# A change to a kernel

A Trainium2 kernel in raw Bass. Each change is traced through the code before it is run; then its result is given, and at the end why.

## The inputs

From the reference program:

~~~python
D_MODEL = 1024
BATCH = 1
SEQ = 256
DEPTH = 1
RET_HEADS = 4
RET_DK = 256
RET_DV = 512
RET_CHUNK = 128
RET_QK_W = RET_HEADS * RET_DK
RET_V_W = RET_HEADS * RET_DV
ATT_GROUPS = ((128, 1), (512, 4), (2048, 16))
N_ATT_GROUPS = len(ATT_GROUPS)
ATT_HEADS_PER_GROUP = 4
ATT_HEAD_DIM = 128
ATT_GROUP_W = ATT_HEADS_PER_GROUP * ATT_HEAD_DIM
N_ATT_HEADS = N_ATT_GROUPS * ATT_HEADS_PER_GROUP
REL_BUCKETS = 32
REL_MAX_DIST = 2048
D_FF = 4 * D_MODEL
N_BRANCHES = 2
RMS_EPS = 1e-6
GN_EPS = 1e-5
ROPE_BASE = 10000.0
IN_SIZES = ([RET_QK_W, RET_QK_W, RET_V_W, RET_V_W]
            + [ATT_GROUP_W] * (3 * N_ATT_GROUPS)
            + [D_MODEL] * N_BRANCHES)
IN_COLS = sum(IN_SIZES)
IN_OFFSETS = [sum(IN_SIZES[:i + 1]) for i in range(len(IN_SIZES) - 1)]
DEPTH_2 = 2
MLA_HEADS = 8
MLA_NOPE = 64
MLA_ROPE = 32
MLA_V = 64
MLA_Q_RANK = 256
MLA_KV_RANK = 128
Q_BLOCK = 128
POS_MAX_OFFSET = 4096
MLSTM_HEADS = 4
MLSTM_DH = 64
MLSTM_CHUNK = 64
M_INIT = -1e30
TOP_K = 2
def setup_inputs(seed=0):
    out = dict(first_inputs(seed))
    for name, value in second_inputs(seed + 1).items():
        if name != "x":
            out[name + "_2"] = value
    return out
def setup_inputs(seed=0):
    import zlib
    import numpy as np
    out = dict(_drawn_inputs(seed))
    spreads = {}
    factors = {'norm1_g': 3.435,
     'ret_gn_g': 5.767,
     'ret_gn_b': 5.675,
     'norm2_g': 2.747,
     'mla_q_norm_2': 8.0,
     'mla_kv_norm_2': 8.0,
     'mlstm_norm_2': 8.0,
     'ssd_conv_b_2': 8.0,
     'ssd_d_2': 8.0,
     'ssd_norm_2': 6.902,
     'router_group_b_2': 8.0,
     'router_expert_b_2': 7.161}
    for name, (base, spread) in spreads.items():
        noise = np.random.default_rng([zlib.crc32(name.encode()), seed]).standard_normal(out[name].shape)
        drawn = base * np.exp(spread * noise) if base else spread * noise
        out[name] = __import__('jax').numpy.asarray(drawn.astype(out[name].dtype))
    for name, factor in factors.items():
        out[name] = (out[name] * factor).astype(out[name].dtype)
    return out
~~~

## The kernel

This version passes the check below. Parts that the changes do not touch are left out, as marked.

~~~python
from contextlib import ExitStack
import concourse.bass as bass
import numpy as np
from concourse import mybir
F32 = mybir.dt.float32
F32R = mybir.dt.float32r
I32 = mybir.dt.int32
ALU = mybir.AluOpType
ACT = mybir.ActivationFunctionType
AX = mybir.AxisListType
P = 128
S = 256
TOK = S // P
# ... lines 14 to 20 left out
BUCKETS, MAX_DIST = 32, 2048
FF_TILES = 4096 // NT
LAYERS = 2
MH, NOPE, ROPE, MV = 8, 64, 32, 64
QD = NOPE + ROPE
# ... lines 26 to 33 left out
ROW_B, ROW_LO = 32, 64
# ... lines 35 to 62 left out
N_POS2 = 3 * UP
L_OUT = L_REST + N_POS2
# ... lines 65 to 103 left out
HALVES = 2
# ... lines 105 to 130 left out
def program(nc, A):
    ctx = ExitStack()
    with ctx:
# ... lines 134 to 150 left out
        with nc.sbuf_tensor("arena", [P, 20480], F32) as arena:
# ... lines 152 to 158 left out
        AC = pb("AC", [P, 4, NT])
# ... lines 160 to 231 left out
        mmax_ready = sem("mmax_ready")
        meT_ready = sem("meT_ready")
        me_ready = sem("me_ready")
        lqk_T = sem("lqk_T")
        lqk_out = sem("lqk_out")
# ... lines 237 to 275 left out
        mo_out = sem("mo_out")
        mo_ready = sem("mo_ready")
# ... lines 278 to 327 left out
        HB = arena[:, 5120:7168].rearrange("p (t n) -> p t n", t=TOK)
        WK = 7168
# ... lines 330 to 349 left out
        me = arena[:, WK + 7192:WK + 8216].rearrange("p (b t s) -> p b t s", b=2, t=TOK)
        meT = arena[:, WK + 8216:WK + 9240].rearrange("p (b n) -> p b n", b=2)
        mmax, mnm, mden, mrden = sm[:, 64:80], sm[:, 80:96], sm[:, 96:112], sm[:, 112:128]
        lw = arena[:, WK + 3096:WK + 5144].rearrange("p (j t s) -> p j t s", j=4, t=TOK)
        lqkT = [HB[:, c // 2, 512 + c % 2 * S:512 + (c % 2 + 1) * S] for c in range(4)]
# ... lines 355 to 539 left out
        def _(act):
            def hi(n, k):
# ... lines 542 to 547 left out
                act.activation(w_hi[:, k % SLOTS, :], w_raw[:, raw, :], ACT.Copy).then_inc(hi_ready, 1)
# ... lines 549 to 551 left out
            def turn_hi(n, dst, c0, nch, free=None):
                for t in range(TOK):
# ... lines 554 to 556 left out
                    act.activation(dst[:, c0:c0 + nch, t * P:(t + 1) * P],
                                   T[:, t, 0:nch * P].rearrange("p (c n) -> p c n", n=P), ACT.Copy).then_inc(t_hi, 1)
# ... lines 559 to 571 left out
            def square(at, t, c):
                act.wait_ge(res_ready, at + HALVES * t + c + 1)
                act.activation(h_sb[:, t, c * NT:(c + 1) * NT], x_sb[:, t, c * NT:(c + 1) * NT], ACT.Square,
                               accum_out=ssq[:, HALVES * t + c:HALVES * t + c + 1]).then_inc(sumsq_ready, 1)
            def turn_hi_x(n, t):
                for b in range(2):
                    act.wait_ge(t_ready, n + b + 1)
                    act.activation(xT_hi[:, 4 * b:4 * b + 4, t * P:(t + 1) * P],
                                   T[:, b, :].rearrange("p (c n) -> p c n", n=P), ACT.Copy).then_inc(t_hi, 1)
# ... lines 581 to 589 left out
            def mod_rows(i):
                act.wait_ge(mod_sum, i + 1)
                v = ADA_ORDER[i]
                act.activation(mod[:, v * D:(v + 1) * D].rearrange("p (b n) -> p b n", b=2), G[:, :, :], ACT.Copy).then_inc(mod_out, 1)
# ... lines 594 to 599 left out
            for h in range(N_AH):
                act.wait_ge(bias_row, h + 1)
                act.activation(bias_vec[:, h, :], row_banks[h % len(row_banks)], ACT.Copy).then_inc(bias_rows_out, 1)
            act.wait_ge(x_loaded, 16)
            for t in range(TOK):
                i = act.activation(h_sb[:, t, :], x_sb[:, t, :], ACT.Square, accum_out=sm[:, 16 + t:17 + t])
# ... lines 606 to 611 left out
            act.activation(mod[:, v * D:v * D + NT], AC[:, 2, :], ACT.Copy).then_inc(shift_out, 1)
            act.wait_ge(mod_sum, 2)
            act.activation(mod[:, v * D + NT:(v + 1) * D], AC[:, 3, :], ACT.Copy).then_inc(mod_out, 1)
# ... lines 615 to 622 left out
            for j in range(N_RET_IN + 1):
                his(U_RET_IN + UP * (j + 1), U_RET_IN + UP * (j + 2))
                if 1 <= j <= 4:
                    for tk in range(TOK):
                        act.wait_ge(rqk_ready, 2 * (j - 1) + tk + 1)
                        act.activation(qkT[:, 4 * (j - 1):4 * j, tk * P:(tk + 1) * P],
                                       T[:, tk, :].rearrange("p (c n) -> p c n", n=P), ACT.Copy).then_inc(rqk_out, 1)
                if 6 <= j < 6 + RH:
                    h = j - 6
                    act.wait_ge(ro_ready, h + 1)
                    act.activation(tile(h), AC[:, 2:4, :], ACT.Copy).then_inc(ro_out, 1)
# ... lines 634 to 651 left out
            for p in range(-UP, N_POS):
                if p < N_POS - 1:
                    his(POS0 + p + SLOTS, POS0 + p + SLOTS + 1)
                if turn_at(p):
                    g, n = turn_at(p)
                    tk, qk = n // 2, n % 2
                    act.wait_ge(aqk_ready, n_turned + 1)
                    act.activation(aqkT[g % 2][:, 4 * qk:4 * qk + 4, tk * P:(tk + 1) * P],
                                   T[:, n % 2, :].rearrange("p (c n) -> p c n", n=P), ACT.Copy).then_inc(aqk_out, 1)
                    n_turned += 1
                k = head_at(p, 1)
                if k is not None:
# ... lines 664 to 666 left out
                    act.activation(a_e[:, k % 2, 0:P], scr[:, k % 2, 0:P], ACT.Exp, bias=anm[:, 2 * k:2 * k + 1],
                                   accum_out=aden[:, 2 * k:2 * k + 1])
                    act.activation(a_e[:, k % 2, P:384], scr[:, k % 2, P:384], ACT.Exp, bias=anm[:, 2 * k + 1:2 * k + 2],
                                   accum_out=aden[:, 2 * k + 1:2 * k + 2]).then_inc(ae_ready, 1)
                k = head_at(p, 5)
                if k is not None:
                    g, h = k // AH, k % AH
                    act.wait_ge(ao_ready, k + 1)
                    act.activation(tile(3 * g)[:, :, h * ADH:(h + 1) * ADH],
                                   AC[:, 3, 0:256].rearrange("p (t n) -> p t n", t=TOK), ACT.Copy).then_inc(ao_out, 1)
                    if k == N_AH - 1:
                        act.wait_ge(lse_diff, 1)
                        act.activation(afac, adiff, ACT.Exp).then_inc(lse_exp, 1)
# ... lines 680 to 726 left out
            act.activation(cosM, sm[:, 96:128].rearrange("p (t n) -> p t n", t=TOK), ACT.Sin).then_inc(trig_ready, 1)
            warm_root()
            his(U_LAYERS, U_LAYERS + 2)
            square(HALVES * TOK, 0, 0)
            square(HALVES * TOK, 0, 1)
            root(R_FINAL, var[0])
            for l in range(LAYERS):
                n = l * L_UNITS + U_LAYERS
                t = l * LT + T_LAYERS
                r = l * LR + R_LAYERS
                if l == 0:
                    his(2, SLOTS - 1, n)
                    square(HALVES * TOK, 1, 0)
                turn_hi_x(t + LT_X, 0)
                if l == 0:
                    square(HALVES * TOK, 1, 1)
                else:
                    his(SLOTS - 1, SLOTS, n)
                root(r, var[1])
                if l == 0:
                    his(SLOTS - 1, SLOTS, n)
                turn_hi_x(t + (LT_X + 2), 1)
                act.wait_ge(x_ready, HALVES * (l * TOK + TOK))
                act.dma_start(mod[:, 0:LN_ROWS], A["rows2"][l, 0:LN_ROWS].partition_broadcast(P))\
                   .then_inc(ln_rows_loaded, 16)
                his(SLOTS, 2 * SLOTS, n)
                act.wait_ge(g_free, l * LM + (G_CREDIT + M_LAYERS + 1))
                for tk in range(TOK):
                    act.activation(HB[:, tk, 0:256], P2[:, tk, 0:256], ACT.Square, accum_out=sm[:, 200 + tk:201 + tk])
                    i = act.activation(HB[:, tk, 256:384], P2[:, tk, 256:384], ACT.Square, accum_out=sm[:, 202 + tk:203 + tk])
                i.then_inc(mla_sumsq, 1)
                root(r + 1, sm[:, 200:204])
                act.wait_ge(sp_in, l + 1)
                act.wait_ge(rows_loaded, l * 32 + 32)
                act.activation(sp_e, sp_e, ACT.Exp)
                act.activation(ea, row2["a_log"], ACT.Exp).then_inc(sp_exp, 1)
                his(L_UKV, L_REST, n)
                turn_hi(t + LT_MLA, yT_hi, 0, 3)
                his(L_REST, L_REST + 2, n)
                for tk in range(TOK):
                    act.wait_ge(unit_used, done(n + L_UQ))
                    kv = (G if tk == 0 else T)[:, :, :].rearrange("p c (h d) -> p (c h) d", d=NOPE + MV)
                    act.activation(KF[:, tk, :].rearrange("p (h d) -> p h d", d=QD)[:, :, 0:NOPE], kv[:, :, 0:NOPE], ACT.Copy)
                    act.activation(V2[:, tk, :].rearrange("p (h d) -> p h d", d=MV), kv[:, :, NOPE:], ACT.Copy).then_inc(kv_out, 1)
                his(L_REST + 2, L_REST + SLOTS, n)
                def turned(m):
                    qk, tk, hg = m // 4, m // 2 % 2, m % 2
                    act.wait_ge(mqkT_ready, l * 8 + m + 1)
                    act.activation((mqT, mkT)[qk][0:QD, 4 * hg:4 * hg + 4, tk * P:(tk + 1) * P],
                                   T[0:QD, m % 2, :].rearrange("p (c n) -> p c n", n=P), ACT.Copy).then_inc(mqkT_out, 1)
                def to_xpad(m):
                    act.wait_ge(sx_T, l * 3 + m + 1)
                    if m < 2:
                        dst, src = xpad[:, 0:4, 2 + m * P:2 + (m + 1) * P], T[:, m, :].rearrange("p (c n) -> p c n", n=P)
                    else:
                        dst, src = xpad[:, 4:6, 2:2 + S], T[:, 0, :].rearrange("p (c n) -> p c n", n=S)
                    act.activation(dst, src, ACT.Copy).then_inc(sx_out, 1)
                def mla_eT(h):
                    act.wait_ge(meT_ready, l * MH + (h + 1))
# ... lines 786 to 795 stand in the diff
                    if p == 3:
                        for m in range(4, 8):
                            turned(m)
                    if p == 4:
                        to_xpad(0)
                        to_xpad(1)
                    if p == 5:
# ... lines 803 to 808 stand in the diff
                    if p == 6:
                        act.wait_ge(pad_ready, l + 1)
                        act.wait_ge(sx_out, l * 3 + 3)
                        for c in range(XBC_CH):
                            i = act.activation(xc[:, c, :], xpad[:, c, 0:S], ACT.Copy, scale=cv_w[:, c, 0:1])
                        i.then_inc(tap_out, 1)
# ... lines 815 to 837 stand in the diff
                act.wait_ge(conv_done, l + 1)
                for c in range(XBC_CH):
                    act.activation(xc[:, c, :], xc[:, c, :], ACT.Silu, bias=cv_b[:, c:c + 1])
                act.activation(P2[:, :, IN2["z"]:IN2["z"] + 256], P2[:, :, IN2["z"]:IN2["z"] + 256], ACT.Silu).then_inc(conv_act, 1)
                def lstm_weights(h):
                    for j in (2 * h, 2 * h + 1):
                        d = j % 2
                        act.wait_ge(lrow_ready, l * 8 + j + 1)
                        if h >= 2 and d == 0:
                            act.wait_ge(lnum_ready, l * LH + h - 1)
                        for st, a, b in spans(d):
                            i = act.activation(lw[:, j % 4, st, a:b], AC[:, d, st * S + a:st * S + b], ACT.Exp,
                                               bias=rows_p[:, st, ROW_B * d + h:ROW_B * d + h + 1])
                        i.then_inc(lexp_ready, 1)
                lstm_weights(0)
                act.wait_ge(sxt_T, l + 1)
                act.activation(XT, T[:, 0, :].rearrange("p (t n) -> p t n", t=TOK), ACT.Copy).then_inc(sxt_out, 1)
                for g in range(SG):
                    act.wait_ge(scb_ready, l * SG + g + 1)
                    act.activation(cbs[g], T[:, 1 - g, :], ACT.Copy).then_inc(scb_out, 1)
                def lstm_out(h):
                    act.wait_ge(lnum_ready, l * LH + h + 1)
                    act.activation(lnum[:, h, :, :, :], G[:, 0, 0:4 * (LDH + 1)].rearrange("p (t d n) -> p t d n", t=TOK, d=2), ACT.Copy).then_inc(lnum_out, 1)
                for h in range(LH):
                    if h >= 1:
                        lstm_weights(h)
                    for j in (2 * h, 2 * h + 1):
                        d = j % 2
                        c = d * SH + h
                        act.wait_ge(srow_ready, l * 8 + j + 1)
                        if h >= 2 and d == 0:
                            act.wait_ge(sy_ready, l * SH + h - 1)
                        for st, a, b in spans(d):
                            i = act.activation(sw[:, j % 4, st, a:b], (AC[:, 2, :], T[:, 1, :])[d][:, st * S + a:st * S + b], ACT.Exp,
                                               bias=ncs[:, st * 8 + c:st * 8 + c + 1])
                        i.then_inc(sexp_ready, 1)
                    if h == 0:
                        act.wait_ge(lfl_in, l + 1)
                        act.activation(lfloor, lfloor, ACT.Exp, scale=-1.0).then_inc(lfl_out, 1)
                    if h >= 1:
                        lstm_out(h - 1)
                    if h == 1:
                        his(L_OUT + SLOTS - 1, L_OUT + SLOTS, n)
                lstm_out(LH - 1)
                def gate_and_roots(q):
                    if q == 0:
                        act.wait_ge(g_free, l * LM + (G_CREDIT + M_LAYERS + N_IN2))
                        act.activation(P2[:, :, IN2["mo"]:IN2["mo"] + 256], P2[:, :, IN2["mo"]:IN2["mo"] + 256], ACT.Sigmoid).then_inc(lgate, 1)
                    if q == 1:
                        root(r + 2, sm[:, 64:72])
                        root(r + 3, sm[:, 72:76])
                    if q == 3:
                        root(r + 4, var[0])
                down_his(n, L_OUT, t + LT_OUT, 4, gate_and_roots, L_MOE)
                for tk in range(TOK):
                    if tk:
                        root(r + 4 + tk, var[tk])
                    turn_hi_x(t + (LT_X2 + 2 * tk), tk)
                for tk in range(TOK):
                    act.wait_ge(x2_ready, HALVES * (l * TOK + (tk + 1)))
                    act.activation(xk_hi[:, tk, :], x_sb[:, tk, :], ACT.Copy).then_inc(xk_ready, 1)
                def gathered(q):
                    act.wait_ge(t_ready, t + (LT_MOE + q + 1))
                    act.activation(xg_hi[:, 2 * q:2 * q + 2, :], AC[:, q, :].rearrange("p (c n) -> p c n", n=S), ACT.Copy).then_inc(t_hi, 1)
# ... lines 902 to 909 left out
                act.activation(rt_e, rt_e, ACT.Exp).then_inc(gexp_out, 1)
# ... lines 911 to 921 left out
                def visit_y_hi(v):
                    m = len(visit_tiles(v)) * 2 * P
                    act.wait_ge(t_ready, t + (LT_VISIT + v + 1))
                    act.activation(yT_hi[:, 0:m // P, 0:P], T[:, v % 2, 0:m].rearrange("p (c n) -> p c n", n=P), ACT.Copy).then_inc(t_hi, 1)
                def out_hi(i):
                    act.wait_ge(unit_used, n + done(down_unit(LAST_VISIT[i], 2)))
                    for b in range(2):
                        act.activation(xg_hi[:, 4 * b:4 * b + 4, i * P:(i + 1) * P], y_bank(i, b), ACT.Copy).then_inc(my_hi, 1)
                visit_silu(0)
                his(L_MOE + 2 * UP - 1, L_MOE + 2 * UP, n)
                for v in range(VISITS):
# ... lines 933 to 936 left out
                    if v == 0:
                        act.activation(hotT, T[:, 1, :].rearrange("p (g n) -> p g n", g=2), ACT.Copy)
# ... lines 939 to 952 left out
        def _(pe):
# ... lines 954 to 1088 left out
            def ret_turn(j):
                for tk in range(TOK):
                    n = 2 * j + tk
# ... lines 1092 to 1094 left out
                    for c in range(4):
                        i = pe.transpose(T[:, tk, c * P:(c + 1) * P], tile(j)[:, tk, c * P:(c + 1) * P], ident[:, :])
# ... lines 1097 to 1144 left out
            def att_qk_turn(g, n, n_turned, n_eT):
                tk, qk = n // 2, n % 2
# ... lines 1147 to 1151 left out
                for c in range(AH):
                    i = pe.transpose(T[:, n % 2, c * P:(c + 1) * P], tile(3 * g + qk)[:, tk, c * P:(c + 1) * P], ident[:, :])
# ... lines 1154 to 1233 left out
            for l in range(LAYERS):
# ... lines 1235 to 1248 left out
                    for b in range(2):
                        w = slice(b * NT, (b + 1) * NT)
                        i = mm3((G, T)[t][:, b, :], yT_hi[:, 2, t * P:(t + 1) * P], yT_lo[:, 2, t * P:(t + 1) * P],
                                w_hi[:, s, w], w_lo[:, s, w], True, True)
                i.then_inc(unit_used, 1)
                pe.wait_ge(g_free, m + 2)
                for c in range(2):
                    pe.wait_ge(lo_ready, n + (L_UQ + c + 1))
                    s = (L_UQ + c) % SLOTS
                    for t in range(TOK):
                        for b, (w0, w1) in enumerate(((0, NT), (NT, MH * QD))):
                            i = mm3(AC[:, 2 * t + b, 0:w1 - w0], yT_hi[:, c, t * P:(t + 1) * P], yT_lo[:, c, t * P:(t + 1) * P],
                                    w_hi[:, s, w0:w1], w_lo[:, s, w0:w1], c == 0, c == 1)
                    i.then_inc(unit_used, 1)
                def running_sums():
                    pe.wait_ge(cum_in, l + 1)
                    cum = AC[:, 3, 0:64].rearrange("p (k n) -> p k n", n=16)
                    pe.matmul(cum[:, 0, :], tri_f, cu[:, 0, :], start=True, stop=True)
                    pe.matmul(cum[:, 1, :], ones, cu[:, 0, :], start=True, stop=False)
                    pe.matmul(cum[:, 1, :], tri_f, cu[:, 1, :], start=False, stop=True)
                    pe.matmul(cum[:, 2, :], tri_b, cu[:, 0, :], start=True, stop=False)
                    pe.matmul(cum[:, 2, :], ones, cu[:, 1, :], start=False, stop=True)
                    pe.matmul(cum[:, 3, :], tri_b, cu[:, 1, :], start=True, stop=True).then_inc(cum_ready, 1)
                def mla_qk_turn(k):
                    qk, tk, hg = k // 4, k // 2 % 2, k % 2
                    pe.wait_ge((q_ready, kv_ready)[qk], l + 1)
                    if k >= 2:
                        pe.wait_ge(mqkT_out, l * 8 + (k - 1))
                    else:
                        pe.wait_ge(kv_out, l * TOK + TOK)
                    for c in range(4):
                        h = 4 * hg + c
                        i = pe.transpose(T[0:QD, k % 2, c * P:(c + 1) * P], (Q, KF)[qk][:, tk, h * QD:(h + 1) * QD], ident[:, :])
                    i.then_inc(mqkT_ready, 1)
                def conv_turn(k):
                    if k == 0:
                        pe.wait_ge(mqkT_out, l * 8 + 8)
                        pe.wait_ge(g_free, m + 3)
                    if k == 2:
                        pe.wait_ge(sx_out, l * 3 + 1)
                    for c in range(4):
                        t, ch = (k, c) if k < 2 else (c % 2, 4 + c // 2)
                        a = IN2["xbc"] + ch * P
                        i = pe.transpose(T[:, k % 2, c * P:(c + 1) * P], P2[:, t, a:a + P], ident[:, :])
                    i.then_inc(sx_T, 1)
                def mla_scores(h):
                    if h >= 1:
                        pe.wait_ge(me_ready, l * MH + h)
                    for t in range(TOK):
                        i = pe.matmul(AC[:, 2, t * S:(t + 1) * S], mqT[0:QD, h, t * P:(t + 1) * P], mkT[0:QD, h, :], start=True, stop=True)
                    i.then_inc(ms_ready, 1)
                def mla_turn(h):
                    pe.wait_ge(me_ready, l * MH + (h + 1))
                    if h >= 2:
                        pe.wait_ge(meT_out, l * MH + (h - 1))
                    for kt in range(TOK):
                        for t in range(TOK):
                            c = kt * TOK + t
                            i = pe.transpose(T[:, h % 2, c * P:(c + 1) * P], me[:, h % 2, t, kt * P:(kt + 1) * P], ident[:, :])
# ... lines 1308 to 1319 stand in the diff
                    for j in (2 * h, 2 * h + 1):
                        if j >= 2:
                            pe.wait_ge(lexp_ready, l * 8 + (j - 1))
                        row(AC[:, j % 2, :], j % 2 * LH + h, (mask_f, mask_b)[j % 2]).then_inc(lrow_ready, 1)
                def row(out, c, mask):
                    pe.matmul(out, sel_r[:, c:c + 1].to_broadcast([P, P]), rowT.unsqueeze(1).to_broadcast([P, TOK, S]), start=True, stop=False)
                    return pe.matmul(out.rearrange("p (q n) -> p q n", n=P)[:, 0:4:3, :], ident_r, mask.unsqueeze(1).to_broadcast([P, 2, P]),
                                     start=False, stop=True)
                def row_columns():
                    for t in range(TOK):
                        i = pe.transpose(G[:, 0, t * P:(t + 1) * P], mrow[:, t * P:(t + 1) * P], ident[:, :])
                    i.then_inc(mcol_ready, 1)
                def ssd_inputs():
                    pe.wait_ge(conv_act, l + 1)
                    pe.wait_ge(meT_out, l * MH + MH)
                    for t in range(TOK):
                        for c in range(2):
                            a = (t * 2 + c) * P
                            i = pe.transpose(T[:, 0, a:a + P], xc[:, c, t * P:(t + 1) * P], ident[:, :])
                    i.then_inc(sxt_T, 1)
                    for g in range(SG):
                        if g == 1:
                            pe.wait_ge(sxt_out, l + 1)
                        for st in range(TOK):
                            i = pe.matmul(T[:, 1 - g, st * S:(st + 1) * S], xc[:, 2 + g, st * P:(st + 1) * P], xc[:, 4 + g, :],
                                          start=True, stop=True)
                        i.then_inc(scb_ready, 1)
                for p in range(N_POS2 + 3):
                    if p == 0:
                        pe.wait_ge(kv_out, l * TOK + TOK)
                    if p == UP:
                        pe.wait_ge(q_out, l + 1)
                    if p == 2 * UP:
                        pe.wait_ge(g_free, m + 3)
                    if p < N_POS2 - 2:
                        up_unit(n, L_REST + p // UP * UP, p % UP, (G, AC, G)[p // UP])
                    elif p < N_POS2 + 2:
                        half = p - (N_POS2 - 2)
                        up_tile(n, L_REST + N_POS2 - UP, UP - 2 + half // TOK, half % TOK, G)
                    if p in (1, 2):
                        mla_qk_turn(2 * p - 2)
                        mla_qk_turn(2 * p - 1)
                    if p == 3:
                        for k in range(4, 8):
                            mla_qk_turn(k)
                    if p == 4:
                        pe.wait_ge(q_out, l + 1)
                        running_sums()
                        conv_turn(0)
                        conv_turn(1)
                    if p == 5:
                        conv_turn(2)
                        pe.wait_ge(sx_out, l * 3 + 2)
                        pe.wait_ge(rows_w, l + 1)
                        for t in range(TOK):
                            i = pe.transpose(T[:, 1, t * P:(t + 1) * P], rows_p[:, t, :], ident[:, :])
                        i.then_inc(rows_T, 1)
                    if 4 <= p < 4 + MH:
                        mla_scores(p - 4)
                    if 6 <= p < 6 + MH:
# ... lines 1380 to 1383 left out
                    if p == N_POS2 + 2:
                        pe.wait_ge(row_ready, l + 1)
                        pe.wait_ge(lqk_out, l * TOK + TOK)
                        mlstm_rows(0)
                        ssd_inputs()
                    if 7 <= p < 7 + MH:
                        mla_values(p - 7)
                    if p == 8:
                        pe.wait_ge(g_free, m + 4)
                        for t in range(TOK):
# ... lines 1394 to 1396 left out
                            i.then_inc(lqk_T, 1)
# ... lines 1398 to 1418 left out
                def lstm_products(h):
                    if h == 0:
                        pe.wait_ge(mo_out, l * MH + MH)
# ... lines 1422 to 1426 left out
                    for st in range(TOK):
                        i = pe.matmul((AC[:, 3, :], T[:, 0, :])[h % 2][:, st * S:(st + 1) * S], lqkT[2 + h // 2][a:a + LDH, st * P:(st + 1) * P],
                                      lqkT[h // 2][a:a + LDH, :], start=True, stop=True)
# ... lines 1430 to 1432 left out
                for h in range(LH + 1):
                    if h < LH:
                        if h == 0:
                            pe.wait_ge(me_ready, l * MH + MH)
# ... lines 1437 to 1453 left out
                down_pairs(n, L_OUT, tb + LT_OUT, lambda q: HB[:, :, q * 256:(q + 1) * 256], 4, heads_wait)
# ... lines 1455 to 1554 left out
        def _(dve):
# ... lines 1556 to 1576 left out
            def rstd(n, ap, scale, eps, meanwhile=None):
                dep()
                dve.tensor_scalar(ap, ap, scale, eps, ALU.mult, ALU.add).then_inc(var_ready, 1)
# ... lines 1580 to 1955 left out
            for l in range(LAYERS):
# ... lines 1957 to 1965 left out
                def in_tile(j):
                    k = L_IN + (j + 1) * UP if j < 2 else L_REST + (j - 1) * UP
                    read_tile(P2[:, :, j * NT:(j + 1) * NT], (G, AC, G, AC, G)[j], n + done(k))
                in_tile(0)
# ... lines 1970 to 1977 left out
                dve.scalar_tensor_tensor(sp_e, SI, -1.0, SI, ALU.mult, ALU.min).then_inc(sp_in, 1)
                dve.wait_ge(mla_sumsq, l + 1)
                dve.tensor_scalar(sm[:, 200:202], sm[:, 200:202], 1.0 / 256, 1e-6, ALU.mult, ALU.add)
                rstd(r + 1, sm[:, 202:204], 1.0 / 128, 1e-6)
                dve.reciprocal(sm[:, 200:202], sm[:, 200:202])
                dep()
                for t in range(TOK):
                    dve.scalar_tensor_tensor(P2[:, t, 0:256], P2[:, t, 0:256], sm[:, 200 + t:201 + t], row2["q_norm"], ALU.mult, ALU.mult)
                    i = dve.scalar_tensor_tensor(P2[:, t, 256:384], P2[:, t, 256:384], sm[:, 202 + t:203 + t], row2["kv_norm"], ALU.mult, ALU.mult)
                i.then_inc(cq_ready, 1)
                dve.wait_ge(lo_ready, n + L_UKV)
                unit_lo(n, L_UKV)
                lo(tb + LT_MLA, yT_hi, yT_lo, 0, 3)
                in_tile(1)
                for k in range(L_UQ, L_REST + 2):
                    unit_lo(n, k)
                dve.wait_ge(unit_used, n + done(L_REST))
                for t in range(TOK):
                    i = dve.tensor_copy(Q[:, t, :], AC_tok[:, t, 0:MH * QD])
                i.then_inc(q_out, 1)
                dep()
                qh = Q.rearrange("p t (h d) -> p t h d", d=QD)
                t1, t2 = [scr[:, b, 0:256].rearrange("p (t h n) -> p t h n", t=TOK, h=MH) for b in range(2)]
                hr = ROPE // 2
                rope(qh[:, :, :, NOPE:NOPE + hr], qh[:, :, :, NOPE + hr:QD], t1, t2,
                     *[v.unsqueeze(2).to_broadcast([P, TOK, MH, hr]) for v in (cosM, sinM)]).then_inc(q_ready, 1)
                unit_lo(n, L_REST + 2)
                dep()
                kr = P2[:, :, IN2["kr"]:IN2["kr"] + ROPE]
                rope(kr[:, :, 0:hr], kr[:, :, hr:ROPE], scr[:, 0, 0:32].rearrange("p (t n) -> p t n", t=TOK),
                     scr[:, 1, 0:32].rearrange("p (t n) -> p t n", t=TOK), cosM, sinM)
                dep()
                dve.wait_ge(kv_out, l * TOK + TOK)
                dve.tensor_copy(KF.rearrange("p t (h d) -> p t h d", d=QD)[:, :, :, NOPE:QD],
                                kr.unsqueeze(2).to_broadcast([P, TOK, MH, ROPE])).then_inc(kv_ready, 1)
                unit_lo(n, L_REST + 3)
                dve.wait_ge(sp_exp, l + 1)
                dve.tensor_scalar(w_sp, sp_e, 2.0, None, ALU.add)
                dep()
                dve.reciprocal(w_sp, w_sp)
                dep()
                dve.tensor_tensor(z_sp, sp_e, w_sp, ALU.mult)
                dep()
                dve.tensor_tensor(w_sp, z_sp, z_sp, ALU.mult)
                dep()
                dve.tensor_scalar(q_sp, w_sp, 1.0 / 17, 1.0 / 15, ALU.mult, ALU.add)
                dep()
                for k in (13, 11, 9, 7, 5, 3, 1):
                    dve.tensor_tensor(q_sp, q_sp, w_sp, ALU.mult)
                    dep()
                    dve.tensor_scalar(q_sp, q_sp, 1.0 / k, None, ALU.add)
                    if k == 5:
                        unit_lo(n, L_REST + 4)
                    dep()
                dve.scalar_tensor_tensor(q_sp, q_sp, 2.0, z_sp, ALU.mult, ALU.mult)
                dep()
                dve.scalar_tensor_tensor(SP, SI, 0.0, q_sp, ALU.max, ALU.add)
                dep()
# ... lines 2036 to 2041 stand in the diff
                                    AC[:, 3, 32 * d:32 * d + 32].rearrange("p (t k d h) -> p t k d h", t=TOK, k=2, d=2)[:, :, :, d, :])
                dep()
                for d in range(2):
# ... lines 2045 to 2051 stand in the diff
                    dep()
                    dve.tensor_scalar(mnm[:, 2 * h:2 * h + 2], mmax[:, 2 * h:2 * h + 2], -QD ** -0.5, None, ALU.mult).then_inc(mmax_ready, 1)
                def mla_out(h):
# ... lines 2055 to 2061 stand in the diff
                        dve.wait_ge(tap_out, l + 1)
                    for c in range(XBC_CH):
                        i = dve.scalar_tensor_tensor(xc[:, c, :], xpad[:, c, k:k + S], cv_w[:, c, k:k + 1], xc[:, c, :], ALU.mult, ALU.add)
                    return i
                def running_max(q):
                    src, dst = scan[q % 2], scan[(q + 1) % 2]
                    for at, shift in ((0, -(2 ** q)), (ROW_B, 2 ** q)):
                        i = dve.tensor_tensor(dst[at:at + 4, P:P + S], src[at:at + 4, P:P + S], src[at:at + 4, P + shift:P + shift + S], ALU.max)
                    if q == 7:
                        i.then_inc(scan_done, 1)
                    dep()
                scan_at = {6: (0, 1), 10: (2, 3), 11: (4,), 12: (5, 6, 7)}
                tap_at = {7: 1, 8: 2, 9: 3, 11: 4}
                def row_low():
                    dve.wait_ge(row_hi, l + 1)
                    dve.tensor_tensor(rowT[ROW_LO:P], mrow[0:ROW_LO], rowT[0:ROW_LO].bitcast(F32), ALU.subtract).then_inc(row_ready, 1)
                for p in range(4, N_POS2 + 4):
                    if p == 4:
# ... lines 2080 to 2085 stand in the diff
                        mla_max(p - 4)
                    if p == N_POS2 + 1:
                        dve.wait_ge(unit_used, n + done(L_REST + 3 * UP))
                        dve.tensor_copy(vaug[:, :, :, 0:LDH], G[:, :, 0:LH * LDH].rearrange("p t (h n) -> p t h n", h=LH))
                        dve.tensor_copy(P2[:, :, IN2["mo"]:IN2["mo"] + 256], G[:, :, LH * LDH:]).then_inc(g_free, 1)
                    if p in tap_at:
                        i = conv_tap(tap_at[p])
                        if tap_at[p] == CONV - 1:
                            i.then_inc(conv_done, 1)
                        dep()
                    if L_REST + p + 2 < L_OUT + SLOTS - 1:
                        unit_lo(n, L_REST + p + 2)
                    if p == 6:
# ... lines 2099 to 2106 stand in the diff
                    dve.tensor_tensor(xdt[:, :, d, :].rearrange("p t (h n) -> p t h n", h=SH), xh,
                                      SP[:, :, 8 + 4 * d:12 + 4 * d].unsqueeze(3).to_broadcast([P, TOK, SH, SP_]), ALU.mult)
                dve.wait_ge(mcol_ready, l + 1)
                col = G[:, 0, 0:TOK * P].rearrange("p (t n) -> p t n", t=TOK)
                for d in range(2):
                    i = dve.tensor_tensor(lfloor[:, :, :, d], col[:, :, ROW_B * d:ROW_B * d + 4].rearrange("p t h -> p h t"),
                                          cs[:, :, 4 * d:4 * d + 4].rearrange("p t h -> p h t"), ALU.add)
                i.then_inc(lfl_in, 1)
                for h in range(LH):
                    dve.wait_ge(lqk_ready, l * LH + (h + 1))
                    for j in (2 * h, 2 * h + 1):
                        dve.wait_ge(lexp_ready, l * 8 + (j + 1))
                        for st, a, b in spans(j % 2):
                            i = dve.scalar_tensor_tensor(lw[:, j % 4, st, a:b], (AC[:, 3, :], T[:, 0, :])[h % 2][:, st * S + a:st * S + b],
                                                         LDH ** -0.5, lw[:, j % 4, st, a:b], ALU.mult, ALU.mult)
                    i.then_inc(lmul_ready, 1)
                    if h == 2:
                        unit_lo(n, L_OUT + SLOTS - 1)
                ysh = ys.rearrange("p t (h n) -> p t h n", h=SH)
                dve.tensor_tensor(ysh, xh, row2["d_skip"].unsqueeze(1).unsqueeze(3).to_broadcast([P, TOK, SH, SP_]), ALU.mult)
                lsum_th, cen_th, csq_th = [v.rearrange("p (t h n) -> p t h n", t=TOK, h=LH) for v in (lsum, cen, csq)]
                var_th = sm[:, 64:72].rearrange("p (t h n) -> p t h n", t=TOK, h=LH)
                def centred(h0, h1):
                    dve.wait_ge(lnum_out, l * LH + h1)
                    hs = slice(h0, h1)
                    below, den = lnum[:, hs, :, :, LDH], lden[:, hs]
                    dve.scalar_tensor_tensor(den, below, -1.0, below, ALU.mult, ALU.max)
                    dep()
                    dve.tensor_tensor(den, den, lfloor[:, hs], ALU.max)
                    dep()
                    dve.reciprocal(den, den)
                    dep()
                    heads_d = [lnum[:, hs, :, d, 0:LDH] for d in range(2)]
                    for d in range(2):
                        dve.tensor_tensor(heads_d[d], heads_d[d], den[:, :, :, d].unsqueeze(3).to_broadcast([P, h1 - h0, TOK, LDH]), ALU.mult)
                    dep()
                    c, q, s = cen_th[:, :, hs, :], csq_th[:, :, hs, :], lsum_th[:, :, hs, :]
                    dve.tensor_tensor(c.rearrange("p t h n -> p h t n"), heads_d[0], heads_d[1], ALU.add)
                    dep()
                    dve.tensor_reduce(s, c, AX.X, ALU.add)
                    dep()
                    dve.tensor_scalar(s, s, -1.0 / LDH, None, ALU.mult)
                    dep()
                    dve.tensor_tensor(c, c, s.to_broadcast([P, TOK, h1 - h0, LDH]), ALU.add)
                    dep()
                    dve.tensor_tensor(q, c, c, ALU.mult)
                    dep()
                    dve.tensor_reduce(var_th[:, :, hs, :], q, AX.X, ALU.add)
                dve.wait_ge(lfl_out, l + 1)
                centred(0, 2)
                down_los(tb + LT_OUT, 0, 1)
                centred(2, LH)
                down_los(tb + LT_OUT, 1, 2)
                rstd(r + 2, sm[:, 64:72], 1.0 / LDH, 1e-5)
                cen8 = cen.rearrange("p (k n) -> p k n", n=LDH)
                dve.tensor_tensor(cen8, cen8, sm[:, 64:72].unsqueeze(2).to_broadcast([P, 8, LDH]), ALU.mult)
                dep()
                cen2 = cen.rearrange("p (t n) -> p t n", t=TOK)
                dve.tensor_tensor(cen2, cen2, wide(row2["mlstm_norm"]), ALU.mult)
                dep()
                dve.wait_ge(lgate, l + 1)
                dve.tensor_tensor(HB[:, :, 512:768], cen2, P2[:, :, IN2["mo"]:IN2["mo"] + 256], ALU.mult).then_inc(lstm_ready, 1)
# ... lines 2169 to 2181 left out
                dve.tensor_tensor(HB[:, :, 768:1024], ys, wide(row2["ssd_norm"]), ALU.mult).then_inc(heads_ready, 1)
# ... lines 2183 to 2344 left out
def weight_stream(a):
# ... lines 2346 to 2350 left out
    for l in range(LAYERS):
# ... lines 2352 to 2363 left out
        parts.append(padded(a["mla_w_uq_2"][l].reshape(2, P, MH * QD), UNIT))
# ... lines 2365 to 2381 left out
        both = np.concatenate([a["expert_w_gate_2"][l], a["expert_w_up_2"][l]], axis=2)
# ... lines 2383 to 2385 left out
def bucket_of(dist):
    exact = BUCKETS // 2
    d = np.maximum(dist, 1).astype(np.float32)
    scale = np.float32(np.log(MAX_DIST / exact))
    large = exact + (np.log(d / np.float32(exact)) / scale * np.float32(BUCKETS - exact)).astype(np.int32)
# ... lines 2391 to 2456 left out
~~~

## The check

Each version is built for the chip and then run in the instruction-level simulator with its race detector on. The run must end, and the outputs must be finite and agree with the reference within bounds. A version can fail by a data race, a semaphore race, a deadlock, NaN or inf, wrong values, a read of memory that it has not written, or a refusal by the build. The simulator fills memory that was never written with NaN and refuses most reads of bytes that still belong to an earlier tile.

## Change 1, to the kernel above

~~~diff
--- before.py
+++ after.py
@@ -786,10 +786,27 @@
                     if h >= 2:
                         act.wait_ge(mo_ready, l * MH + (h - 1))
                     act.activation(meT[:, h % 2, :], T[:, h % 2, :], ACT.Copy).then_inc(meT_out, 1)
+                def lqk_copies():
+                    for tk in range(TOK):
+                        act.wait_ge(lqk_T, l * TOK + tk + 1)
+                        for c in range(4):
+                            i = act.activation(lqkT[c][:, tk * P:(tk + 1) * P], AC[:, tk, c * P:(c + 1) * P], ACT.Copy)
+                        i.then_inc(lqk_out, 1)
                 for p in range(N_POS2 + 1):
                     if p >= 1 and p != N_POS2 - 1:
                         ahead = L_REST + SLOTS + min(p - 1, N_POS2 - 2)
                         his(ahead, ahead + 1, n)
+                    h = p - 5
+                    if 0 <= h < MH:
+                        act.wait_ge(mmax_ready, l * MH + h + 1)
+                        if h >= 2:
+                            act.wait_ge(meT_ready, l * MH + h - 1)
+                        for tk in range(TOK):
+                            i = act.activation(me[:, h % 2, tk, :], AC[:, 2, tk * S:(tk + 1) * S], ACT.Exp, scale=QD ** -0.5,
+                                               bias=mnm[:, 2 * h + tk:2 * h + tk + 1], accum_out=mden[:, 2 * h + tk:2 * h + tk + 1])
+                        i.then_inc(me_ready, 1)
+                    if p == 10:
+                        lqk_copies()
                     if p in (1, 2):
                         turned(2 * p - 2)
                         turned(2 * p - 1)
@@ -803,6 +820,7 @@
                         to_xpad(2)
                         act.wait_ge(rows_T, l + 1)
                         act.activation(mrow, T[:, 1, 0:S], ACT.Copy).then_inc(rows_out, 1)
+                    if p == 7:
                         act.activation(masks_r, masks, ACT.Copy)
                         act.activation(sel_r, sel, ACT.Copy)
                         act.activation(ident_r, ident[:, :], ACT.Copy)
@@ -815,23 +833,8 @@
                     if p == 8:
                         act.wait_ge(unit_used, n + done(L_REST + 2 * UP))
                         act.activation(P2[:, :, 3 * NT:4 * NT], AC[:, 0:2, :], ACT.Copy).then_inc(g_free, 1)
-                    h = p - 5
-                    if 0 <= h < MH:
-                        act.wait_ge(mmax_ready, l * MH + h + 1)
-                        if h >= 2:
-                            act.wait_ge(meT_ready, l * MH + h - 1)
-                        for tk in range(TOK):
-                            i = act.activation(me[:, h % 2, tk, :], AC[:, 2, tk * S:(tk + 1) * S], ACT.Exp, scale=QD ** -0.5,
-                                               bias=mnm[:, 2 * h + tk:2 * h + tk + 1], accum_out=mden[:, 2 * h + tk:2 * h + tk + 1])
-                        i.then_inc(me_ready, 1)
                     if 0 <= p - 6:
                         mla_eT(p - 6)
-                    if p == 9:
-                        for tk in range(TOK):
-                            act.wait_ge(lqk_T, l * TOK + tk + 1)
-                            for c in range(4):
-                                i = act.activation(lqkT[c][:, tk * P:(tk + 1) * P], AC[:, tk, c * P:(c + 1) * P], ACT.Copy)
-                            i.then_inc(lqk_out, 1)
                 mla_eT(MH - 1)
                 act.wait_ge(scan_done, l + 1)
                 act.activation(rowT[0:ROW_LO], mrow[0:ROW_LO], ACT.Copy).then_inc(row_hi, 1)
@@ -1308,12 +1311,12 @@
                     i.then_inc(meT_ready, 1)
                 def mla_values(h):
                     pe.wait_ge(meT_out, l * MH + (h + 1))
-                    if h >= 1:
-                        pe.wait_ge(mo_out, l * MH + h)
+                    if h >= 2:
+                        pe.wait_ge(mo_out, l * MH + h - 1)
                     for t in range(TOK):
                         for kt in range(TOK):
                             c = kt * TOK + t
-                            i = pe.matmul(AC[:, 3, t * MV:(t + 1) * MV], meT[:, h % 2, c * P:(c + 1) * P],
+                            i = pe.matmul(AC[:, 3, (h % 2 * TOK + t) * MV:(h % 2 * TOK + t + 1) * MV], meT[:, h % 2, c * P:(c + 1) * P],
                                           V2[:, kt, h * MV:(h + 1) * MV], start=kt == 0, stop=kt == TOK - 1)
                     i.then_inc(mo_ready, 1)
                 def mlstm_rows(h):
@@ -2036,6 +2039,7 @@
                 dve.tensor_scalar(cu[:, :, 0:8], SP[:, :, 0:8], -1.0, None, ALU.mult)
                 dve.scalar_tensor_tensor(cu[:, :, 8:16], SP[:, :, 8:16], -1.0, wide(ea), ALU.mult, ALU.mult).then_inc(cum_in, 1)
                 unit_lo(n, L_REST + 5)
+                in_tile(2)
                 dve.wait_ge(cum_ready, l + 1)
                 for d in range(2):
                     dve.tensor_copy(cs.rearrange("p t (k d h) -> p t k d h", k=2, d=2)[:, :, :, d, :],
@@ -2045,7 +2049,6 @@
                     dve.tensor_tensor(rows_p[:, :, ROW_B * d:ROW_B * d + 4], GT[:, :, 8 * d:8 * d + 4], cs[:, :, 4 * d:4 * d + 4], ALU.subtract)
                 dve.tensor_scalar(ncs.rearrange("p (t c) -> p t c", t=TOK), cs[:, :, 8:16], -1.0, None, ALU.mult)
                 dve.tensor_copy(rows_p[:, :, 4:12], cs[:, :, 8:16]).then_inc(rows_w, 1)
-                in_tile(2)
                 def mla_max(h):
                     dve.wait_ge(ms_ready, l * MH + (h + 1))
                     dve.tensor_reduce(mmax[:, 2 * h:2 * h + 2], AC[:, 2, :].rearrange("p (t n) -> p t n", t=TOK), AX.X, ALU.max)
@@ -2055,7 +2058,7 @@
                     dve.reciprocal(mrden[:, 2 * h:2 * h + 2], mden[:, 2 * h:2 * h + 2])
                     dep()
                     dve.wait_ge(mo_ready, l * MH + (h + 1))
-                    dve.tensor_tensor(HB[:, :, h * MV:(h + 1) * MV], AC[:, 3, 0:2 * MV].rearrange("p (t n) -> p t n", t=TOK),
+                    dve.tensor_tensor(HB[:, :, h * MV:(h + 1) * MV], AC[:, 3, h % 2 * 2 * MV:(h % 2 + 1) * 2 * MV].rearrange("p (t n) -> p t n", t=TOK),
                                       mrden[:, 2 * h:2 * h + 2].unsqueeze(2).to_broadcast([P, TOK, MV]), ALU.mult).then_inc(mo_out, 1)
                 def conv_tap(k):
                     if k == 1:
@@ -2080,6 +2083,8 @@
                         dve.wait_ge(mqkT_out, l * 8 + 8)
                         dve.memset(xpad[:, :, 0:2], 0.0)
                         dve.memset(xpad[:, :, S + 2:S + 4], 0.0).then_inc(pad_ready, 1)
+                    if p == N_POS2 + 2:
+                        row_low()
                     if 8 <= p < 8 + MH:
                         mla_out(p - 8)
                     if 4 <= p < 4 + MH:
@@ -2099,8 +2104,6 @@
                         dve.wait_ge(rows_out, l + 1)
                     for q in scan_at.get(p, ()):
                         running_max(q)
-                    if p == N_POS2 + 2:
-                        row_low()
                 xh = XT.rearrange("p t (h n) -> p t h n", h=SH)
                 dve.wait_ge(sxt_out, l + 1)
                 for d in range(2):
~~~

### Trace

1. Hunks in diff order.
 - ACT: `lqk_copies` is defined; it reads AC banks 0 and 1, writes `lqkT`, waits `lqk_T`, increments `lqk_out`. The exp block for h = p - 5 moves to just after `his`; `lqk_copies()` runs at p == 10.
 - ACT: the copies to `masks_r`, `sel_r`, `ident_r` move from p == 5 to p == 7.
 - ACT: the old exp block and the old p == 9 copies are removed.
 - PE: `mla_values` gets two slots inside AC bank 3, and its `mo_out` wait is loosened by one head.
 - DVE: `in_tile(2)` moves before the `cum_ready` wait.
 - DVE: `mla_out` reads the slot h % 2 of AC bank 3.
 - DVE: `row_low()` moves to the start of the p == N_POS2 + 2 trip.

2. Constants. `scan_at` ends at 12, and `mla_values(p - 7)` must reach head 7 inside `range(N_POS2 + 3)`, so N_POS2 = 12 and UP = 4 fit. ACT runs p = 0..12, PE p = 0..14, DVE p = 4..15.

3. Moved exp: can it stall ACT? At p = 5, `me` for head 0 waits `mmax_ready` 1, from DVE `mla_max(0)` at p = 4. That needs `ms_ready` 1 from PE at p = 4, after `conv_turn(0)` and `conv_turn(1)`, whose `mqkT_out` 8 comes from ACT p = 3. `to_xpad(2)` follows the exp, but only PE's p == 5 part feeds it, and DVE asks for `rows_out` only at p = 6. At p = 8, head 3 waits `mmax_ready` 4: DVE p = 7, PE scores(3) at p = 7; neither needs the p == 8 copy that raises `g_free`. At p = 12, head 7 needs `mmax_ready` 8 from DVE p = 11, which needs scores(7) at PE p = 11. No cycle appears here.

4. `lqk_copies` at p = 10. The transposes are at PE p = 8, after `pe.wait_ge(g_free, m + 4)`, met by ACT at p = 8. The visible consumer of `lqk_out` is `pe.wait_ge(lqk_out, l * TOK + TOK)` at p = 14. `lqkT` sits in HB columns 512 to 1023, while `mla_out` writes columns 0 to 511. Lines 1398 to 1418 are left out. The printed wait closes it.

5. The mask copies at p = 7 still precede `row_hi` on ACT. PE reads `sel_r` and `ident_r` in `row` after `pe.wait_ge(row_ready, l + 1)`, and `row_ready` follows `row_hi`. The printed readers are covered. The buffers' addresses are left out, so aliasing cannot be tested.

6. `in_tile(2)` earlier. It reads G after `done(L_REST + UP)`, which PE reaches at p = 3, before `running_sums`. The units up to L_REST + 3 already have their `unit_lo` calls above. The `cum_in` increment precedes the move, so `running_sums` is not held by it. `conv_turn(0)` wants `g_free` m + 3, now raised earlier. Nothing waits in a circle.

7. `row_low` earlier at DVE p = 14: could it wait for something that needs `mla_out(6)`? `row_hi` follows ACT's `mla_eT(7)`, which needs `meT_ready` 8 and `mo_ready` 6. `mla_turn(7)` is at PE p = 13, ahead of `mla_values(6)`. `mla_values(5)` at p = 12 waits `mo_out` 4, from `mla_out(3)` at DVE p = 11. `scan_done` comes from p = 12. So `row_hi` arrives without `mla_out(6)`. PE p = 14 then passes `row_ready`, and `mla_values(7)` waits `mo_out` 6, from `mla_out(5)` at DVE p = 13. No deadlock.

8. The two slots, bytes first. For h even the columns are 0 to 127, for h odd 128 to 255: `(h % 2 * TOK + t) * MV` with TOK = 2, MV = 64. `mla_out` reads `h % 2 * 128` to `+128`, the same columns. Reuse of slot h % 2 by head h waits `mo_out` ≥ l * MH + h - 1, which says `mla_out(h - 2)` is done. At h = 2 that is `mo_out` 1. The byte ranges are ordered. Each t group finishes its two kt steps before the next `start`; clearing the bank's bits leaves the finished data of the other slot, so the sums stay correct.

9. The bank. AC bank 3 is one 2 KiB bank, and both slots lie in its first 1 KiB on all 128 partitions. Is PE's write for head h ordered against DVE's read for head h - 1? The Trainium skill's PSUM page says a TensorE write and a VectorE read of one bank and quadrant at the same time collide even at disjoint columns, and that guards must go by bank.
 - First trip, h = 1, PE p = 8: `pe.wait_ge(meT_out, l * MH + 2)`, and no `mo_out` wait, since `if h >= 2` fails. DVE p = 8 runs `mla_out(0)` after `mo_ready` 1. PE raises `mo_ready` 1 at p = 7, then goes on.
 - Other waits at PE p = 8: scores(4) wants `me_ready` 4, which depends on `mla_max(3)` at DVE p = 7, before `mla_out(0)`. `mla_turn(2)` wants `me_ready` 3 and `meT_out` 1. ACT's `mla_eT(1)` waits only `meT_ready`.
 None of these implies `mo_out` 1.

10. Middle trip, h = 4, PE p = 11: `mo_out` ≥ 3 covers `mla_out(2)`. `mla_out(3)` is at DVE p = 11. scores(7) at PE p = 11 wants `me_ready` 7, hence `mla_max(6)` at DVE p = 10, again before `mla_out(3)`. Last trip, h = 7, PE p = 14: `row_ready` is raised by `row_low` before `mla_out(6)`, so it does not order that read; `mo_out` 6 covers only `mla_out(5)`. In the old order `mo_out` ≥ h closed every one of these. Now the write of head h and the read of head h - 1 in bank 3 have no order for h = 1 to 7.

11. Other users of bank 3. The `cum` reads end before `rows_w`, which PE waits for at p = 5, before `mla_values(0)`. `lstm_products(0)` waits `mo_out` l * MH + MH. Both close.

12. Weighing. No cycle of waits, no wrong bytes and no unwritten read is found in the printed lines. The fault left is the unordered PE write beside a DVE read in AC bank 3, first at h = 1 of layer 0. Its bytes are disjoint, so the forecast depends on the check treating a bank as the unit, as the skill demands. A PSUM bank conflict is expected, with a pass possible if only bytes are compared or the two never meet in time.

Verdict before the run: it fails with a data race (chance of passing: 27 in 100).

### Result

The version failed with a data race.

~~~text
PsumBankConflict: PSUM bank conflict (core 0): DVE READ(AC) and the earlier PE WRITE(AC) both use PSUM bank 5, partitions 0-31, and nothing orders them: the earlier instruction is PE instruction #3052 and engine DVE is only synchronized with PE instructions through #3030.
Prior Instruction I-7234 :  PE Matmult out=[dt.float32@AC_set+1728:[[2048, 128], [1, 64]]] in=[dt.float32@mod_set+5632:[[6144, 128], [1, 64]], dt.float32@arena_set+16280:[[20480, 128], [1, 128]]] start_tensor_calc=False stop_tensor_calc=True tile_size=(128, 128) tile_position=(0, 0)  update:S[mo_ready]++1
Current Instruction I-11491 : DVE TensorTensor wait:S[mo_ready]>=1 out=[dt.float32@arena_set+5120:[[20480, 128], [1024, 2], [1, 64]]] in=[dt.float32@AC_set+1536:[[2048, 128], [1, 128]], dt.float32@sm_set+112:[[896, 128], [1, 2], [0, 64]]] op=AluOpType.mult  update:S[mo_out]++1
~~~

## Trying a fix

Step 9 found it: `mo_ready` >= 1 lets DVE read AC+1536..1663 for head 0, while head 1's matmul writes from AC+1728, both in PSUM bank 5. DVE is ordered only through PE #3030, not #3052. `mla_values(h)` must again await `mla_out(h - 1)`; no other bank is evidently free.

~~~diff
--- before.py
+++ after.py
@@ -1312,6 +1312,6 @@
                 def mla_values(h):
                     pe.wait_ge(meT_out, l * MH + (h + 1))
-                    if h >= 2:
-                        pe.wait_ge(mo_out, l * MH + h - 1)
+                    if h >= 1:
+                        pe.wait_ge(mo_out, l * MH + h)
                     for t in range(TOK):
                         for kt in range(TOK):
~~~

`mo_out` >= l * MH + h places each write of head h after the read of head h - 1, for heads 1 to 7. Slots and all moved blocks stay. At PE p = 14, `row_low` precedes `mla_out(6)`, whose `mo_ready` 7 came at PE p = 13, so no wait circle forms. The remaining risk is a fault of the moved mask or `lqkT` copies against left-out lines, which seems small. Chance of passing: 84 in 100.

The patched version passed the check.

The run confirms that `mo_out` >= l * MH + h orders the pair; the patched version was not run on a chip. The patch cures the fault without surplus order: each write into bank 3 has to follow the previous head's read. It gives up the overlap that the two slots were meant to allow, though the slots and all moved blocks stay. The forecast's risk in left-out lines was a guess, and no further fault appeared.

## Why change 1 failed

Two engines' accesses to PSUM need an order per bank and quadrant, not per byte. The rule comes from the Trainium skill's PSUM page, and the checker asks for the same. Before the change `if h >= 1` with `mo_out >= l * MH + h` supplied that order, so `mla_out(h - 1)` ended before `mla_values(h)` started.

A run on the chip could go wrong when the two overlap in time: that page gives a TensorE write with a VectorE read in one bank and quadrant as a collision, disjoint columns included, with wrong data mostly read. Not run on a chip.

The trace in hindsight. Steps 9 and 10 decided it, and they hold: the missing `mo_out` order, first at h = 1, and the guard counted by bank rather than byte. Step 8's byte ranges hold too, but disjoint columns do not help here.

Step 12's doubt whether only bytes are compared is settled: the checker goes by bank and partitions and asks for an order. Steps 7 and 9 lean on the call of `mla_turn`, which is left out; step 4 leaves 1398 to 1418 open, and step 5 the mask addresses. Step 2 infers N_POS2 = 12. The patched version keeps the moves of steps 3 to 7 and passed, so the check found no second fault in them.

To carry over. When a PSUM buffer is split into two slots so that a wait can be loosened by one trip, check whether both slots lie in the same bank and quadrant; if so, the producer on one engine still needs the previous trip's reader on the other engine to have finished.
